# A change to a kernel

A Trainium2 kernel in Tile for eight cores. Each change is traced through the code before it is run; then its result is given, and at the end why.

## The inputs

From the reference program:

~~~python
D_MODEL = 1024
BATCH = 1
SEQ = 512
DEPTH = 1
GLA_HEADS = 4
GLA_QK = D_MODEL // 2
GLA_V = D_MODEL
GLA_DK = GLA_QK // GLA_HEADS
GLA_DV = GLA_V // GLA_HEADS
GLA_LOWRANK = 16
GLA_LOGIT_NORM = 16.0
HGRN_EXPAND = 128
HGRN_HEADS = D_MODEL // HGRN_EXPAND
HGRN_K = D_MODEL
HGRN_V = D_MODEL
HGRN_DV = HGRN_V // HGRN_HEADS
D_FF = ((8 * D_MODEL // 3 + 255) // 256) * 256
CONV_W = 3
CHUNK = 64
EPS = 1e-6
IN_SIZES = (GLA_QK, GLA_QK, GLA_V, GLA_V, GLA_LOWRANK,
            HGRN_K, HGRN_K, HGRN_V, HGRN_V, D_MODEL, D_MODEL)
D_IN = sum(IN_SIZES)
kernel_name = "hybrid_gla_hgrn2_convffn_adaln"
_drawn_inputs = setup_float32
def setup_float32(seed: int = 0) -> dict:
    key = jax.random.key(0)
    ks = jax.random.split(key, 20)
    def nrm(k, shape, scale):
        return jax.random.normal(k, shape, jnp.float32) * scale
    return {
        "x": nrm(ks[0], (BATCH, SEQ, D_MODEL), 1.0),
        "c": nrm(ks[1], (BATCH, D_MODEL), 1.0),
        "w_ada": nrm(ks[2], (DEPTH, D_MODEL, 6 * D_MODEL), 0.5 * D_MODEL ** -0.5),
        "b_ada": nrm(ks[3], (DEPTH, 6 * D_MODEL), 0.02),
        "norm_mix_w": 1.0 + nrm(ks[4], (DEPTH, D_MODEL), 0.02),
        "w_in": nrm(ks[5], (DEPTH, D_MODEL, D_IN), D_MODEL ** -0.5),
        "w_gk2": nrm(ks[6], (DEPTH, GLA_LOWRANK, GLA_QK), GLA_LOWRANK ** -0.5),
        "b_gk2": nrm(ks[7], (DEPTH, GLA_QK), 0.1),
        "gla_norm_w": 1.0 + nrm(ks[8], (DEPTH, GLA_DV), 0.02),
        "hgrn_lb": nrm(ks[9], (DEPTH + 1, HGRN_K), 0.1),
        "hgrn_norm_w": 1.0 + nrm(ks[10], (DEPTH, HGRN_DV), 0.02),
        "w_out": nrm(ks[11], (DEPTH, D_MODEL, D_MODEL), D_MODEL ** -0.5),
        "norm_ffn_w": 1.0 + nrm(ks[12], (DEPTH, D_MODEL), 0.02),
        "w_up": nrm(ks[13], (DEPTH, D_MODEL, 2 * D_FF), D_MODEL ** -0.5),
        "conv_w": nrm(ks[14], (DEPTH, CONV_W, 2 * D_FF), CONV_W ** -0.5),
        "conv_b": nrm(ks[15], (DEPTH, 2 * D_FF), 0.02),
        "w_down": nrm(ks[16], (DEPTH, D_FF, D_MODEL), D_FF ** -0.5),
        "final_norm_w": 1.0 + nrm(ks[17], (D_MODEL,), 0.02),
    }
def setup_float32(seed=0):
    import zlib
    import numpy as np
    out = dict(_drawn_inputs(seed))
    spreads = {}
    factors = {'b_ada': 2.736,
     'norm_mix_w': 8.0,
     'w_gk2': 2.728,
     'b_gk2': 8.0,
     'gla_norm_w': 27.145,
     'hgrn_lb': 8.0,
     'hgrn_norm_w': 22.985,
     'norm_ffn_w': 22.748,
     'conv_b': 21.99,
     'final_norm_w': 8.503}
    for name, (base, spread) in spreads.items():
        noise = np.random.default_rng([zlib.crc32(name.encode()), seed]).standard_normal(out[name].shape)
        drawn = base * np.exp(spread * noise) if base else spread * noise
        out[name] = __import__('jax').numpy.asarray(drawn.astype(out[name].dtype))
    for name, factor in factors.items():
        out[name] = (out[name] * factor).astype(out[name].dtype)
    return out
def setup_inputs():
    return {k: jnp.asarray(v).astype(jnp.bfloat16) for k, v in setup_float32(0).items()}
~~~

## The kernel

This version passes the check below.

~~~python
import numpy as np
import ml_dtypes
from concourse import mybir
import concourse.bass as bass
from concourse.alu_op_type import AluOpType as OP
BF = mybir.dt.bfloat16
F32 = mybir.dt.float32
ACT = mybir.ActivationFunctionType
AX = mybir.AxisListType
R8 = ("core_a", "core_b", "hbm")
R4 = ("core_a", "core_b")
EPS = 1e-6
OFF = dict(gq=0, gk=512, gv=1024, gg=2048, glr=3072, hq=3088, hf=4112, hi=5136, hg=6160, ma=7184, mb=8208)
def input_shard_spec():
    return {
        "c": (None, R8),
        "w_ada": (None, R8, None),
        "w_gk2": (None, None, R4),
        "b_gk2": (None, R4),
        "gla_norm_w": (None, "hbm"),
        "hgrn_lb": (None, R8),
    }
def kernel(tc, ins, outs):
    nc = tc.nc
    v, s, g, te = nc.vector, nc.scalar, nc.gpsimd, nc.tensor
    out = outs[0]
    NH, TN = 2, 256
    PC = ((0, 0, 32), (1, 0, 16), (1, 16, 16))
    pid = nc.sync.partition_id()
    ident_np = np.eye(128, dtype=np.float32).astype(ml_dtypes.bfloat16)
    pp_ = np.arange(128)[:, None] % 64
    mask_np = np.tile((np.arange(64)[None, :] >= pp_).astype(np.int16), (1, 4))
    sel_np = (np.arange(8)[:, None] // 2 == np.arange(8)[None, :] // 2).astype(np.float32) / 2
    ident_d = nc.inline_tensor(ident_np, name="c_ident")
    mask_d = nc.inline_tensor(mask_np, name="c_mask")
    sel_d = nc.inline_tensor(sel_np, name="c_sel")
    JM = ((0, 128), (1, 128), (2, 96))
    with tc.sbuf_pool(name="sb", bufs=1) as sb, tc.sbuf_pool(name="wk", bufs=1) as wk, \
            tc.psum_pool(name="ps", bufs=1) as ps, tc.manual_schedule(engines={
                mybir.EngineType.Activation, mybir.EngineType.SP, mybir.EngineType.DVE, mybir.EngineType.Pool, mybir.EngineType.PE}):
        def pj(name, shape=(128, 512), dt=F32):
            return ps.tile(list(shape), dt, name=name, tag="pj", bufs=3)
        def la(name, shape=(128, 512), dt=F32):
            return ps.tile(list(shape), dt, name=name, tag="la", bufs=2)
        def tl(name, shape, dt=F32, **kw):
            return sb.tile(list(shape), dt, name=name, **kw)
        def wt(name, shape, dt=F32, **kw):
            return wk.tile(list(shape), dt, name=name, **kw)
        c_sb = tl("c_sb", (128, 1), BF)
        c_act = tl("c_act", (128, 1), BF)
        wada = tl("wada", (128, 6144), BF, tag="wd")
        x_sb = tl("x_sb", (128, 4, 1024), BF, tag="xw")
        xo = tl("xo", (64, 1024), BF)
        xoT = tl("xoT", (128, 8, 64))
        hT = tl("hT", (128, 8, 512), BF)
        rowsA = tl("rowsA", (56, 128), BF)
        rowsB = tl("rowsB", (19, 128), BF)
        gt0 = tl("gt0", (1, 8))
        gt1 = tl("gt1", (1, 8))
        vec = tl("vec", (128, 80))
        cvr = tl("cvr", (8, 384), BF)
        cvv = tl("cvv", (128, 3, 8))
        ident = tl("ident", (128, 128), BF)
        mask = tl("mask", (128, 4, 64), mybir.dt.int16)
        rst = tl("rst", (128, 512))
        sel = tl("sel", (128, 8))
        wrow = tl("wrow", (128, 256), BF)
        one1024 = tl("one1024", (128, 128), BF)
        epsc = tl("epsc", (128, 1))
        wglr = tl("wglr", (128, 8, 32), BF)
        wgk0 = tl("wgk0", (16, 128), BF)
        wgs = tl("wgs", (128, 128), BF)
        whh = tl("whh", (128, 8, 2, 128), BF)
        wqk = tl("wqk", (128, 8, 2, 128), BF)
        wv = tl("wv", (128, 8, 2, 128), BF)
        wg = tl("wg", (128, 8, 4, 128), BF)
        wout = tl("wout", (128, 8, 1024), BF)
        wup = tl("wup", (128, 8, 2, 352), BF)
        adap = tl("adap", (128, 48))
        adag0 = tl("adag0", (128, 8, 16))
        adag1 = tl("adag1", (128, 8, 32))
        ada = tl("ada", (128, 48))
        ss = [tl(f"ss{h}", (128, 2)) for h in range(NH)]
        sx = [tl(f"sx{h}", (128, 2, 2)) for h in range(NH)]
        ssg = [tl(f"ssg{h}", (128, 8, 2)) for h in range(NH)]
        merged = [tl(f"merged{h}", (128, 8, 32), BF) for h in range(NH)]
        mg = [tl(f"mg{h}", (128, 8, 32), BF) for h in range(NH)]
        h2 = [[tl(f"h2{h}{i}", (128, 4, 32), BF) for i in range(2)] for h in range(NH)]
        H2 = [[tl(f"H2{h}{i}", (128, 8, 4, 32), BF) for i in range(2)] for h in range(NH)]
        hres = [tl(f"hres{h}", (128, 8, 32)) for h in range(NH)]
        hrs = [tl(f"hrs{h}", (128, 2, 8, 32), BF) for h in range(NH)]
        act = [[tl(f"act{p}{j}", (128, 8 * PC[p][2]), BF) for j in range(3)] for p in range(3)]
        pd = [[tl(f"pd{p}{q}", (128, 8, 4, PC[p][2]), BF) for q in range(2)] for p in range(3)]
        rv = [[tl(f"rv{p}{q}", (128, 8, 4, PC[p][2]), BF) for q in range(2)] for p in range(3)]
        fin = [tl(f"fin{h}", (128, 256), BF) for h in range(NH)]
        fin = [fin[0][:], fin[1][0:64], fin[1][64:128]]
        allt = [tl(f"allf{h}", (128, 8, 256), BF) for h in range(NH)]
        allf = [allt[0][:], allt[1][0:64], allt[1][64:128]]
        fmod = tl("fmod", (128, 8))
        gfb = tl("gfb", (128, 8), BF)
        identf = tl("identf", (128, 128))
        gfr = tl("gfr", (128, 1024), BF)
        shared = [adag0, adag1] + ssg + mg + H2[0] + H2[1] + rv[0] + rv[1] + rv[2] + allt
        with tc.collective(replica_groups=[list(range(8))], shared_outs=[t[:] for t in shared], sems=len(shared) + 4) as cc:
            semi = iter(cc.sems)
            def xchg(dst, src, **kw):
                sm = next(semi)
                n = cc.remote_dma_broadcast_einops(dst, src, remote_sem=sm, **kw)
                cc.wait_inc(sm, n, acquire=[dst])
            D = nc.sync.dma_start
            GD = nc.gpsimd.dma_start
            gate_i = [0]
            def gate(dep):
                i = gate_i[0]
                gate_i[0] += 1
                D(out=gt1[0:1, i:i + 1], in_=dep)
            D(out=c_sb[:], in_=ins["c"].rearrange("o p -> p o"))
            D(out=wada[:, 0:2048], in_=ins["w_ada"][0, :, 0:2048])
            D(out=rowsA[0:48, :], in_=ins["b_ada"][0].rearrange("(k p) -> k p", p=128))
            D(out=rowsA[48:56, :], in_=ins["norm_mix_w"][0].rearrange("(k p) -> k p", p=128))
            xr = ins["x"][0].rearrange("(a p) d -> p a d", p=128)
            for a in range(4):
                D(out=x_sb[:, a, :], in_=xr[:, a, :])
            W = ins["w_in"][0].rearrange("(k p) c -> p k c", p=128)
            GD(out=ident[:], in_=ident_d[:])
            g.memset(wglr[:], 0.0)
            GD(out=wgk0[:], in_=ins["w_gk2"][0])
            zz = tl("zz", (128, 128), BF)
            epsr = tl("epsr", (1, 128))
            oner = tl("oner", (1, 32))
            nhalf = tl("nhalf", (128, 1))
            g.memset(nhalf[:], -0.5)
            v.memset(epsr[:], EPS)
            v.memset(oner[:], 1.0)
            v.memset(cvr[:], 0.0)
            v.memset(zz[:], 0.0)
            v.memset(one1024[:], 1.0 / 1024)
            g.tensor_copy(identf[:], ident[:])
            v.memset(epsc[:], EPS)
            v.memset(wgs[:], 0.0)
            def warm(dep, n):
                pw = ps.tile([128, 512], F32, name="pw", tag="u", bufs=1)
                for _ in range(n):
                    te.matmul(pw[:], zz[:, 0:128], dep, start=True, stop=True)
            s.activation(c_act[:], c_sb[:], ACT.Silu)
            s.preload_act_table_set("natural_log_exp_and_others")
            rs = tl("rs", (128, 2, 4))
            lnx = tl("lnx", (128, 4))
            rstd = tl("rstd", (128, 4))
            pa = la("pa", (128, 16))
            for i in range(16):
                te.matmul(pa[:, i:i + 1], wada[:, i * 128:i * 128 + 128], c_act[:], start=True, stop=True)
            v.tensor_copy(adap[:, 0:16], pa[:])
            sm0 = next(semi)
            n0 = cc.remote_dma_broadcast_einops(adag0[:], adap[:, 0:16], remote_sem=sm0, repeat="R p f -> S p R f")
            g.tensor_copy(gt0[0:1, 0:1], adap[0:1, 0:1])
            GD(out=wglr[:, :, 0:16], in_=W[:, :, OFF["glr"]:OFF["glr"] + 16])
            gate(gt0[0:1, 0:1])
            cc.wait_inc(sm0, n0, acquire=[adag0[:]])
            pv = la("pv", (128, 80), BF)
            te.transpose(pv[:, 0:56], rowsA[:], ident[0:56, 0:56])
            dg = tl("dg", (128, 4, 128), BF)
            amod = tl("amod", (128, 8))
            PT = ("o", "la", "pj", "o", "la", "o", "la", "pj")
            pts = {}
            def x_sq(a):
                junk = wt("junk", (128, 1024), BF, tag="bd", bufs=2)
                s.activation(junk[:, 0:512], x_sb[:, a, 0:512], ACT.Square, accum_out=rs[:, 0, a:a + 1])
                v.scalar_tensor_tensor(junk[:, 512:1024], x_sb[:, a, 512:1024], 1.0, x_sb[:, a, 512:1024], op0=OP.mult, op1=OP.mult,
                                       accum_out=rs[:, 1, a:a + 1])
                v.tensor_tensor(rs[:, 0, a:a + 1], rs[:, 0, a:a + 1], rs[:, 1, a:a + 1], op=OP.add)
                if a < 3:
                    warm(x_sb[:, a, 0:512], 2)
            def x_rstd(a, n=1):
                s.activation(lnx[:, a:a + n], rs[:, 0, a:a + n], ACT.Ln, bias=epsc[:], scale=1.0 / 1024)
                s.activation(rstd[:, a:a + n], lnx[:, a:a + n], ACT.Exp, scale=-0.5)
            def x_dg(a):
                v.tensor_scalar(dg[:, a, :], ident[:], rstd[:, a:a + 1], None, op0=OP.mult)
            def x_pt(k, a):
                if k not in pts:
                    pts[k] = ps.tile([128, 512], F32, name="pt", tag=PT[k], bufs=dict(o=2, la=2, pj=3)[PT[k]])
                te.matmul(pts[k][:, a * 128:a * 128 + 128], x_sb[:, a, k * 128:k * 128 + 128], dg[:, a, :], start=True, stop=True)
            def x_ev(k):
                if k % 2 == 0:
                    v.tensor_scalar(hT[:, k, :], pts[k][:], amod[:, k:k + 1], ada[:, k:k + 1], op0=OP.mult, op1=OP.add)
                else:
                    s.activation(hT[:, k, :], pts[k][:], ACT.Identity, bias=ada[:, k:k + 1], scale=amod[:, k:k + 1])
            x_sq(0)
            x_sq(1)
            v.tensor_copy(vec[:, 0:56], pv[:, 0:56])
            x_rstd(0)
            x_sq(2)
            x_dg(0)
            x_sq(3)
            x_rstd(1, 2)
            x_rstd(3)
            x_dg(1)
            x_dg(2)
            v.tensor_reduce(ada[:, 0:16], adag0[:].rearrange("p r f -> p f r"), axis=AX.X, op=OP.add)
            v.tensor_tensor(ada[:, 0:16], ada[:, 0:16], vec[:, 0:16], op=OP.add)
            x_dg(3)
            v.scalar_tensor_tensor(amod[:], ada[:, 8:16], 1.0, vec[:, 48:56], op0=OP.add, op1=OP.mult)
            g.memset(rst[:], 1.0)
            g.memset(rst[:].rearrange("p (n u) -> p n u", u=64)[:, :, 0], 0.0)
            KK = [wt(f"KK{h}", (128, 2, 4, 128), BF) for h in range(NH)]
            scm = [wt(f"scm{h}", (128, 4, 128), BF) for h in range(NH)]
            for h in range(NH):
                g.memset(KK[h][:, :, :, 32:64], 0.0)
                g.memset(scm[h][:], 0.0)
            phf = pj("phf")
            phq = pj("phq")
            def hk(k, w, dst):
                te.matmul(dst[:], whh[:, k, w, :], hT[:, k, :], start=k == 0, stop=k == 7)
            for a in range(4):
                for k in range(5):
                    x_pt(k, a)
            warm(x_sb[:, 3, 0:512], 1)
            head = (pid // 2) * 128
            own = pid * 128
            cof = pid * 352
            def wl(dst, n, off):
                D(out=dst, in_=W[:, :, bass.ds(OFF[n] + off, 128)])
            wl(whh[:, :, 1, :], "hf", own)
            wl(whh[:, :, 0, :], "hq", own)
            D(out=rowsB[0:1, :], in_=ins["b_gk2"][:, :])
            D(out=rowsB[1:3, :], in_=ins["hgrn_lb"][:, :])
            D(out=rowsB[3:11, :], in_=ins["norm_ffn_w"][0].rearrange("(k p) -> k p", p=128))
            D(out=rowsB[11:19, :], in_=ins["final_norm_w"].rearrange("(k p) -> k p", p=128))
            wl(wqk[:, :, 1, :], "gk", head)
            wl(wqk[:, :, 0, :], "gq", head)
            wl(wv[:, :, 0, :], "gv", own)
            wl(wv[:, :, 1, :], "hi", own)
            for i, n in enumerate(("gg", "hg", "ma", "mb")):
                wl(wg[:, :, i, :], n, own)
            D(out=mask[:].rearrange("p a c -> p (a c)"), in_=mask_d[:])
            D(out=sel[:], in_=sel_d[bass.ds(pid, 1), :].broadcast_to([128, 8]))
            D(out=wrow[:, 0:128], in_=ins["gla_norm_w"][:, :].broadcast_to([128, 128]))
            D(out=wrow[:, 128:256], in_=ins["hgrn_norm_w"][:, :].broadcast_to([128, 128]))
            for a in range(2):
                D(out=wada[:, 2048 + a * 2048:4096 + a * 2048], in_=ins["w_ada"][0, :, 2048 + a * 2048:4096 + a * 2048])
            wdn = tl("wdn", (128, 4, 1024), BF, tag="xw")
            D(out=cvr[0:6, 0:352], in_=ins["conv_w"][0].rearrange("s (g c) -> (s g) c", g=2)[:, bass.ds(cof, 352)])
            D(out=cvr[6:8, 0:352], in_=ins["conv_b"][0].rearrange("(g c) -> g c", g=2)[:, bass.ds(cof, 352)])
            D(out=xo[0:32, :], in_=ins["x"][0, bass.ds(pid * 32, 32), :])
            for a in range(2):
                D(out=xo[32 + a * 16:48 + a * 16, :], in_=ins["x"][0, bass.ds(pid * 16 + 256 + a * 128, 16), :])
            wor = ins["w_out"][0].rearrange("(k p) d -> p k d", p=128)
            for k in range(0, 8, 2):
                D(out=wout[:, k:k + 2, :], in_=wor[:, k:k + 2, :])
            wur = ins["w_up"][0].rearrange("(k p) (g c) -> p k g c", p=128, g=2)
            def load_wup(k0, k1):
                for k in range(k0, k1, 2):
                    for gi in range(2):
                        D(out=wup[:, k:k + 2, gi, :], in_=wur[:, k:k + 2, gi, bass.ds(cof, 352)])
            load_wup(0, 2)
            for k in range(5):
                x_ev(k)
            for k in range(8):
                hk(k, 1, phf)
                if k < 3:
                    for a in range(4):
                        x_pt(k + 5, a)
                    x_ev(k + 5)
            s.preload_act_table_set("silu_and_others")
            pvb = la("pvb", (128, 20), BF)
            te.transpose(pvb[:, 0:19], rowsB[:], ident[0:19, 0:19])
            pg = la("pg")
            for k in range(8):
                jj = k % 4
                te.matmul(pg[32 * jj:32 * jj + 32, :], wglr[:, k, :], hT[:, k, :], start=k < 4, stop=k >= 4, tile_position=(0, 32 * jj))
            for k in range(8):
                hk(k, 0, phq)
            v.tensor_copy(vec[:, 72:75], pvb[:, 0:3])
            v.tensor_copy(vec[:, 56:72], pvb[:, 3:19])
            lbt = tl("lbt", (128, 6))
            v.tensor_tensor(lbt[:, 0:1], vec[:, 73:74], vec[:, 74:75], op=OP.subtract)
            s.activation(lbt[:, 1:2], lbt[:, 0:1], ACT.Tanh, scale=0.5)
            v.tensor_scalar(lbt[:, 2:3], lbt[:, 1:2], -0.25, 0.25, op0=OP.mult, op1=OP.add)
            v.tensor_scalar(lbt[:, 3:4], lbt[:, 1:2], 0.25, 0.75, op0=OP.mult, op1=OP.add)
            v.tensor_scalar(lbt[:, 4:5], lbt[:, 1:2], 0.25, -0.25, op0=OP.mult, op1=OP.add)
            bgk = tl("bgk", (128, 1))
            v.tensor_scalar(bgk[:], vec[:, 72:73], 1.0 / 16, None, op0=OP.mult)
            for j in range(4):
                v.tensor_scalar(wgs[32 * j:32 * j + 16, :], wgk0[:], 1.0 / 16, None, op0=OP.mult)
            def proj(dst, w):
                for k in range(8):
                    te.matmul(dst, w[:, k, :], hT[:, k, :], start=k == 0, stop=k == 7)
            glr = wt("glr", (128, 512), BF)
            pk = la("pk")
            th = wt("th", (128, 512))
            qs = wt("qs", (128, 512), BF)
            ab = wt("ab", (128, 512))
            mn = wt("mn", (128, 512))
            key = wt("key", (128, 512), BF)
            s.activation(th[:], phf[:], ACT.Tanh, scale=0.5)
            s.activation(qs[:], phq[:], ACT.Silu)
            s.preload_act_table_set("natural_log_exp_and_others")
            LG = wt("LG", (128, 2, 512))
            b = wt("b", (128, 2, 512))
            s.activation(LG[:, 1, :], th[:], ACT.Ln, bias=lbt[:, 3:4], scale=lbt[:, 2:3])
            v.tensor_copy(glr[:], pg[:])
            te.matmul(pk[:], wgs[:], glr[:], start=True, stop=True)
            v.tensor_scalar(key[:], th[:], lbt[:, 4:5], lbt[:, 2:3], op0=OP.mult, op1=OP.add)
            v.tensor_scalar(mn[:], pk[:], bgk[:], 0.0, op0=OP.add, op1=OP.min)
            s.activation(ab[:], pk[:], ACT.Abs, bias=bgk[:])
            s.activation(ab[:], ab[:], ACT.Exp, scale=-16.0)
            s.activation(ab[:], ab[:], ACT.Ln, bias=1.0)
            v.tensor_tensor_scan(b[:, 1, :], rst[:], LG[:, 1, :], 0.0, op0=OP.mult, op1=OP.add)
            vv = wt("vv", (128, 4, 256), BF)
            pvs = []
            def vvcp(a2):
                s.activation(vv[:, a2 * 2:a2 * 2 + 2, :], pvs[a2][:], ACT.Copy)
            pgk = ps.tile([128, 512], F32, name="pgk", tag="o", bufs=2)
            proj(pgk[:], wqk[:, :, 1, :])
            pgq = ps.tile([128, 512], F32, name="pgq", tag="o", bufs=2)
            proj(pgq[:], wqk[:, :, 0, :])
            for a2 in range(2):
                pvv = pj("pvv", (128, 2, 256))
                for a in range(2):
                    t0 = (a2 * 2 + a) * 128
                    for k in range(8):
                        te.matmul(pvv[:, a, :], hT[:, k, t0:t0 + 128], wv[:, k].rearrange("p g c -> p (g c)"), start=k == 0, stop=k == 7)
                pvs.append(pvv)
            e1 = wt("e1", (128, 2, 512), BF)
            e2 = wt("e2", (128, 2, 512), BF)
            qq = [wt(f"qq{h}", (128, 2, TN), BF) for h in range(NH)]
            kkf = [wt(f"kkf{h}", (128, 2, TN), BF) for h in range(NH)]
            qe = [wt(f"qe{h}", (128, 2, TN), BF) for h in range(NH)]
            kd = [wt(f"kd{h}", (128, 2, TN), BF) for h in range(NH)]
            ex = wt("ex", (128, 2, 48))
            sc_ = 128.0 ** -0.5
            def decay(hd):
                bh = b[:, hd, :]
                b4 = bh.rearrange("p (n u) -> p n u", u=32)
                bc = bh.rearrange("p (n u) -> p n u", u=64)
                bd = wt("bd", (128, 16, 32), bufs=2)
                v.tensor_tensor(bd[:], b4, b4[:, :, 15:16].broadcast_to([128, 16, 32]), op=OP.subtract)
                sm = wt("sm", (128, 48), bufs=2)
                g.tensor_copy(sm[:, 0:16], b4[:, :, 15])
                g.tensor_tensor(sm[:, 16:32].rearrange("p (n u) -> p n u", u=2),
                                bc[:, :, 63:64].broadcast_to([128, 8, 2]), bc[:, :, 15:48:32], op=OP.subtract)
                g.tensor_tensor(sm[:, 32:40], bc[:, :, 47], bc[:, :, 15], op=OP.subtract)
                g.tensor_copy(sm[:, 40:48], bc[:, :, 63])
                bdf = bd[:].rearrange("p n u -> p (n u)")
                s.activation(e2[:, hd, :], bdf, ACT.Exp, scale=-1.0)
                s.activation(e1[:, hd, :], bdf, ACT.Exp)
                s.activation(ex[:, hd, :], sm[:], ACT.Exp)
            def scaled_a(hd, h):
                cs = slice(h * TN, h * TN + TN)
                kh, qh, K = kkf[h][:, hd, :], qq[h][:, hd, :], KK[h]
                v.tensor_tensor(kh, (key if hd else pgk)[:, cs], e2[:, hd, cs], op=OP.mult)
                kk4 = kh.rearrange("p (n u) -> p n u", u=64)
                g.tensor_copy(K[:, hd, :, 0:32], kk4[:, :, 0:32])
                g.tensor_copy(K[:, hd, :, 96:128], kk4[:, :, 32:64])
                v.scalar_tensor_tensor(qh, (qs if hd else pgq)[:, cs], sc_, e1[:, hd, cs], op0=OP.mult, op1=OP.mult)
            def scaled_b(hd, h):
                exh = ex[:, hd, :]
                kh, qh, K = kkf[h][:, hd, :], qq[h][:, hd, :], KK[h]
                kk4 = kh.rearrange("p (n u) -> p n u", u=64)
                v.tensor_tensor(K[:, hd, :, 64:96], kk4[:, :, 0:32], exh[:, 32 + 4 * h:36 + 4 * h].unsqueeze(2).broadcast_to([128, 4, 32]), op=OP.mult)
                v.tensor_tensor(kd[h][:, hd, :].rearrange("p (n u) -> p n u", u=32), kh.rearrange("p (n u) -> p n u", u=32),
                                exh[:, 16 + 8 * h:24 + 8 * h].unsqueeze(2).broadcast_to([128, 8, 32]), op=OP.mult)
                (g if h else v).tensor_tensor(qe[h][:, hd, :].rearrange("p (n u) -> p n u", u=32), qh.rearrange("p (n u) -> p n u", u=32),
                                exh[:, 8 * h:8 * h + 8].unsqueeze(2).broadcast_to([128, 8, 32]), op=OP.mult)
            def scaled(hd, h):
                scaled_a(hd, h)
                scaled_b(hd, h)
            decay(1)
            g.tensor_scalar(wrow[:], wrow[:], 0.5, None, op0=OP.mult)
            vvcp(0)
            v.scalar_tensor_tensor(LG[:, 0, :], ab[:], -1.0 / 16, mn[:], op0=OP.mult, op1=OP.add)
            v.tensor_tensor_scan(b[:, 0, :], rst[:], LG[:, 0, :], 0.0, op0=OP.mult, op1=OP.add)
            decay(0)
            vvcp(1)
            s.preload_act_table_set("silu_and_others")
            scaled(1, 0)
            scaled(0, 0)
            def ada2_send():
                pb = la("pb", (128, 32))
                for i in range(32):
                    te.matmul(pb[:, i:i + 1], wada[:, 2048 + i * 128:2048 + i * 128 + 128], c_act[:], start=True, stop=True)
                v.tensor_copy(adap[:, 16:48], pb[:])
                xchg(adag1[:], adap[:, 16:48], repeat="R p f -> S p R f")
            S = {}
            G = [wt(f"G{h}", (128, 2, 256), BF) for h in range(NH)]
            def attn_a(h):
                pkt = la("pkt", (128, 2, 2, 128), BF)
                kdT = wt("kdT", (128, 2, 2, 128), BF, bufs=2)
                for hd in (1, 0):
                    for a in range(2):
                        te.transpose(pkt[:, hd, a, :], kd[h][:, hd, a * 128:a * 128 + 128], ident[:])
                psc = la("psc", (128, 2, 2, 64))
                for hd in (1, 0):
                    for c in range(4):
                        q0 = 64 * (c % 2)
                        te.matmul(psc[q0:q0 + 64, hd, c // 2, 0:32], KK[h][:, hd, c, 0:64], qq[h][:, hd, c * 64:c * 64 + 32], start=True, stop=True)
                        te.matmul(psc[q0:q0 + 64, hd, c // 2, 32:64], KK[h][:, hd, c, 64:128], qq[h][:, hd, c * 64 + 32:c * 64 + 64], start=True, stop=True)
                s.activation(kdT[:], pkt[:], ACT.Copy)
                sch = scm[h]
                for q0 in (0, 64):
                    v.copy_predicated(sch[q0:q0 + 64, :, q0:q0 + 64], mask[q0:q0 + 64], psc[q0:q0 + 64].rearrange("p a b c -> p (a b) c"))
                return kdT
            def attn_b(h, kdT, fill):
                sch = scm[h]
                oT = ps.tile([128, 2, 2, 128], F32, name="oT", tag="o", bufs=2)
                oTs[h] = oT
                U = [ps.tile([128, 4, 128], F32, name="U", tag="u", bufs=1), la("U1", (128, 4, 128))]
                for c in range(4):
                    for hd in (1, 0):
                        q0, ga = 64 * (c % 2), h * 2 + c // 2
                        te.matmul(U[c % 2][:, hd * 2 + c // 2, :], kdT[q0:q0 + 64, hd, c // 2, :], vv[q0:q0 + 64, ga, hd * 128:hd * 128 + 128], start=True, stop=True)
                for c in range(4):
                    for hd in (1, 0):
                        q0, gc, a = 64 * (c % 2), h * 4 + c, c // 2
                        prev = S.get((hd, gc))
                        dst = oT[q0:q0 + 64, a, hd, :]
                        te.matmul(dst, sch[:, hd * 2 + a, q0:q0 + 64], vv[:, h * 2 + a, hd * 128:hd * 128 + 128], start=True, stop=prev is None)
                        if prev is not None:
                            te.matmul(dst, qe[h][:, hd, c * 64:c * 64 + 64], prev[:], start=False, stop=True)
                        if gc < 7:
                            nx = tl(f"S{hd}{gc + 1}", (128, 128), BF)
                            u_ = U[c % 2][:, hd * 2 + a, :]
                            if prev is None:
                                s.activation(nx[:], u_, ACT.Copy)
                            else:
                                v.scalar_tensor_tensor(nx[:], prev[:], ex[:, hd, 40 + gc:41 + gc], u_, op0=OP.mult, op1=OP.add)
                            S[(hd, gc + 1)] = nx
                            yield
                    fill()
            sgs = {}
            def gates_mm(a):
                pgt = pj("pgt")
                sgs[a] = [pgt]
                for k in range(8):
                    te.matmul(pgt[:], hT[:, k, a * 128:a * 128 + 128], wg[:, k].rearrange("p g c -> p (g c)"), start=k == 0, stop=k == 7)
                    yield
            def gates_act(a):
                pgt = sgs[a][0]
                sg = wt("sg", (128, 256), BF, bufs=4)
                tm = wt("tm", (128, 256), BF, bufs=4)
                s.activation(sg[:], pgt[:, 0:256], ACT.Silu)
                s.activation(tm[:], pgt[:, 256:512], ACT.Tanh, scale=0.5)
                g.tensor_tensor(sg[:], sg[:], wrow[:], op=OP.mult)
                sgs[a] = [sg, tm]
            def gates_g(a):
                sg, tm = sgs[a]
                v.scalar_tensor_tensor(G[a // 2][:, a % 2, :], tm[:], 1.0, sg[:], op0=OP.add, op1=OP.mult)
            def run(*gens):
                gens = list(gens)
                while gens:
                    for q in list(gens):
                        try:
                            next(q)
                        except StopIteration:
                            gens.remove(q)
            def filler(gen, n):
                def f():
                    for _ in range(n):
                        next(gen, None)
                return f
            def stats(h, oT):
                for hd in (0, 1):
                    for a in range(2):
                        jq = wt("jq", (128, 128), BF, bufs=2)
                        s.activation(jq[:], oT[:, a, hd, :], ACT.Square, accum_out=sx[h][:, 1, a:a + 1] if hd else ss[h][:, a:a + 1])
                xchg(ssg[h][:], ss[h][:], repeat="R p f -> S p R f")
            def merge(h, oT):
                s8 = wt("s8", (128, 8, 2), bufs=2)
                rr = wt("rr", (128, 2, 2), bufs=2)
                v.tensor_tensor(s8[:], ssg[h][:], sel[:].unsqueeze(2).broadcast_to([128, 8, 2]), op=OP.mult)
                yield
                v.tensor_reduce(sx[h][:, 0, :], s8[:].rearrange("p r f -> p f r"), axis=AX.X, op=OP.add)
                if h == 0:
                    v.tensor_scalar(sx[h][:], sx[h][:], 1.0 / 128, EPS, op0=OP.mult, op1=OP.add)
                    g.tensor_tensor(rr[:], sx[h][:], nhalf[:].unsqueeze(2).broadcast_to([128, 2, 2]), op=OP.pow)
                else:
                    s.activation(rr[:], sx[h][:], ACT.Ln, bias=epsc[:], scale=1.0 / 128)
                    s.activation(rr[:], rr[:], ACT.Exp, scale=-0.5)
                yield
                pm = la("pm", (128, 2, 128), BF)
                m1 = [wt("m1", (128, 128), BF, bufs=2) for _ in range(2)]
                m2 = [wt("m2", (128, 128), BF, bufs=2) for _ in range(2)]
                for a in range(2):
                    v.scalar_tensor_tensor(m2[a][:], oT[:, a, 1, :], rr[:, 1, a:a + 1], G[h][:, a, 128:256], op0=OP.mult, op1=OP.mult)
                    yield
                    v.scalar_tensor_tensor(m1[a][:], oT[:, a, 0, :], rr[:, 0, a:a + 1], G[h][:, a, 0:128], op0=OP.mult, op1=OP.mult)
                    yield
                for a in range(2):
                    v.tensor_tensor(m1[a][:], m1[a][:], m2[a][:], op=OP.add)
                    te.transpose(pm[:, a, :], m1[a][:], ident[:])
                yield
                if h == 0:
                    v.tensor_copy(merged[h][:].rearrange("p r t -> p (r t)"), pm[:].rearrange("p a t -> p (a t)"))
                else:
                    v.tensor_copy(merged[h][:].rearrange("p r (a t) -> p r a t", a=2), pm[:].rearrange("p a (r t) -> p r a t", r=8))
                xchg(mg[h][:], merged[h][:], rearrange="R p S t -> S p R t")
                yield
            def bc8(ap, n):
                return ap.unsqueeze(2).broadcast_to([128, 8, n])
            def ada2_recv():
                v.tensor_reduce(ada[:, 16:48], adag1[:].rearrange("p r f -> p f r"), axis=AX.X, op=OP.add)
                v.tensor_tensor(ada[:, 16:48], ada[:, 16:48], vec[:, 16:48], op=OP.add)
                v.tensor_copy(gfb[:], ada[:, 40:48])
                v.scalar_tensor_tensor(fmod[:], ada[:, 32:40], 1.0, vec[:, 56:64], op0=OP.add, op1=OP.mult)
            def xo_conv():
                px = la("px", (128, 8, 64), BF)
                for k in range(8):
                    te.transpose(px[:, k, :], xo[:, k * 128:k * 128 + 128], ident[0:64, 0:64])
                s.activation(xoT[:], px[:], ACT.Copy)
                pc = la("pc", (128, 3, 8), BF)
                for j in range(3):
                    te.transpose(pc[:, j, :], cvr[:, j * 128:j * 128 + 128], ident[0:8, 0:8])
                s.activation(cvv[:], pc[:], ACT.Copy)
            pys = {}
            def post_mm(h):
                py = la("py", (128, 8, 32))
                pys[h] = py
                for j in range(8):
                    for r in range(8):
                        te.matmul(py[:, j, :], wout[:, r, j * 128:j * 128 + 128], mg[h][:, r, :], start=r == 0, stop=r == 7)
            def post(h, fill=lambda: None):
                py = pys[h]
                hr = hres[h][:]
                tmp = wt("tmp", (128, 8, 32), tag="y", bufs=2)
                v.tensor_tensor(tmp[:], py[:], bc8(ada[:, 16:24], 32), op=OP.mult)
                yield
                v.tensor_tensor(hr, tmp[:], xoT[:, :, h * 32:h * 32 + 32], op=OP.add)
                yield
                sq2 = wt("sq2", (128, 8, 32), BF, tag="sq3", bufs=2)
                s.activation(sq2[:], hr, ACT.Square)
                pq = la("pq", (128, 32))
                for j in range(8):
                    te.matmul(pq[:], one1024[:], sq2[:, j, :], start=j == 0, stop=j == 7)
                yield
                hA = wt("hA", (128, 8, 32), bufs=2)
                v.tensor_tensor(hA[:], hr, bc8(fmod[:], 32), op=OP.mult)
                fill()
                r2 = wt("r2", (128, 32), bufs=2)
                s.activation(r2[:], pq[:], ACT.Ln, bias=epsc[:])
                s.activation(r2[:], r2[:], ACT.Exp, scale=-0.5)
                for i in (0, 4):
                    v.tensor_tensor(hA[:, i:i + 4], hA[:, i:i + 4], r2[:].unsqueeze(1).broadcast_to([128, 4, 32]), op=OP.mult)
                yield
                for i in (0, 1):
                    v.tensor_tensor(h2[h][i][:], hA[:, 4 * i:4 * i + 4], ada[:, 24 + 4 * i:28 + 4 * i].unsqueeze(2).broadcast_to([128, 4, 32]), op=OP.add)
                    xchg(H2[h][i][:].rearrange("p r k t -> p r (k t)"), h2[h][i][:].rearrange("p k t -> p (k t)"), repeat="R p f -> S p R f")
                yield
            ub = {}
            pus, cah = {}, {}
            PEC = {(p, j): ((), (0,), ((), (0,), (0, 1))[j])[p] for p in range(3) for j in range(3)}
            def cw(j, gi, si):
                return cvv[0:JM[j][1], j, si * 2 + gi:si * 2 + gi + 1]
            dgws = []
            def diag_w(n, pool=False):
                if not dgws:
                    dgws.append(tl("dgw", (128, 18, 128), BF, tag="wd"))
                    dgws.append(iter(range(18)))
                for _ in range(n):
                    i = next(dgws[1])
                    j, gi, si = i // 6, i // 3 % 2, i % 3
                    sc = cvv[:, j, si * 2 + gi:si * 2 + gi + 1]
                    if pool:
                        g.tensor_scalar(dgws[0][:, i, :], ident[:], sc, None, op0=OP.mult)
                    else:
                        s.activation(dgws[0][:, i, :], ident[:], ACT.Copy, scale=sc)
            def up(p, j, mid=lambda: None):
                m = JM[j][1]
                h, t0, tn = PC[p]
                pu = pus[(p, j)] = pj("pu", (128, 2, 8 * tn))
                for i in range(2):
                    for gi in range(2):
                        for k in range(4 * i, 4 * i + 4):
                            te.matmul(pu[0:m, gi, :], wup[:, k, gi, j * 128:j * 128 + m], H2[h][i][:, :, k % 4, t0:t0 + tn],
                                      start=k == 0 and gi == 0, stop=k == 7 and gi == 1)
                        if (i, gi) == (1, 0):
                            mid()
            def conv(p, j, hook=lambda: None, fill=lambda: None):
                m, n = JM[j][1], 8 * PC[p][2]
                pu = pus[(p, j)]
                u = ub[(p, j)] = tl(f"ub{p}{j}", (128, 2, n + 2), BF)
                if p == 0:
                    g.memset(u[0:m, :, 0:2], 0.0)
                else:
                    pn = 8 * PC[p - 1][2]
                    g.tensor_copy(u[0:m, :, 0:2], ub[(p - 1, j)][0:m, :, pn:pn + 2])
                cas = cah[(p, j)] = [None if gi in PEC[(p, j)] else wt(f"ca{n}", (128, n), BF, bufs=4) for gi in range(2)]
                if 0 in PEC[(p, j)]:
                    s.activation(u[0:m, :, 2:n + 2], pu[0:m], ACT.Copy)
                else:
                    s.activation(u[0:m, 0, 2:n + 2], pu[0:m, 0, :], ACT.Copy)
                    s.activation(cas[0][0:m], pu[0:m, 0, :], ACT.Identity, bias=cw(j, 0, 3), scale=cw(j, 0, 2))
                    s.activation(u[0:m, 1, 2:n + 2], pu[0:m, 1, :], ACT.Copy)
                hook()
                if 1 not in PEC[(p, j)]:
                    g.tensor_scalar(cas[1][0:m], u[0:m, 1, 2:n + 2], cw(j, 1, 2), cw(j, 1, 3), op0=OP.mult, op1=OP.add)
                for gi in range(2):
                    if gi in PEC[(p, j)]:
                        continue
                    for si in (1, 0):
                        v.scalar_tensor_tensor(cas[gi][0:m], u[0:m, gi, si:si + n], cw(j, gi, si), cas[gi][0:m], op0=OP.mult, op1=OP.add)
                        fill()
            def conv_pe(p, j):
                m, n = JM[j][1], 8 * PC[p][2]
                for gi in PEC[(p, j)]:
                    for si in range(3):
                        te.matmul(pus[(p, j)][0:m, gi, :], dgws[0][0:m, j * 6 + gi * 3 + si, 0:m], ub[(p, j)][0:m, gi, si:si + n], start=si == 0, stop=si == 2)
            def ffn_act(p, j):
                m, n = JM[j][1], 8 * PC[p][2]
                sl = wt(f"sl{n}", (128, n), BF, bufs=2)
                pu, cas = pus[(p, j)], cah[(p, j)]
                if cas[0] is None:
                    s.activation(sl[0:m], pu[0:m, 0, :], ACT.Silu, bias=cw(j, 0, 3))
                else:
                    s.activation(sl[0:m], cas[0][0:m], ACT.Silu)
                if cas[1] is None:
                    v.scalar_tensor_tensor(act[p][j][0:m, :], pu[0:m, 1, :], cw(j, 1, 3), sl[0:m], op0=OP.add, op1=OP.mult)
                else:
                    v.tensor_tensor(act[p][j][0:m, :], sl[0:m], cas[1][0:m], op=OP.mult)
            pps = {}
            def down_mm(p, js):
                n = 8 * PC[p][2]
                ni = 512 // n
                if p not in pps:
                    pps[p] = [ps.tile([128, ni, n], F32, name="pp", tag=tg, bufs=nb)
                              for tg, nb in (("o", 2), ("o", 2), ("u", 1), ("pj", 3))[0:8 // ni]]
                for j in js:
                    m = JM[j][1]
                    for jd in range(8):
                        i = jd % ni
                        te.matmul(pps[p][jd // ni][:, i, :], wdn[0:m, j, jd * 128:jd * 128 + 128], act[p][j][0:m, :],
                                  start=j == 0 and i == 0, stop=j == 2 and i == ni - 1)
            def down_x(p):
                def send(q):
                    xchg(rv[p][q][:].rearrange("p r i t -> p r (i t)"), pd[p][q][:].rearrange("p r i t -> p r (i t)"),
                         rearrange="R p S f -> S p R f")
                if p:
                    for q in range(2):
                        src = pps[p][q][:].rearrange("p i (r t) -> p r i t", r=8)
                        if q and p == 2:
                            v.tensor_copy(pd[p][q][:], src)
                        else:
                            s.activation(pd[p][q][:], src, ACT.Copy)
                        send(q)
                    return
                for q in range(4):
                    dst = pd[p][q // 2][:, :, (q % 2) * 2:(q % 2) * 2 + 2, :]
                    src = pps[p][q][:].rearrange("p i (r t) -> p r i t", r=8)
                    if q % 2:
                        v.tensor_copy(dst, src)
                        send(q // 2)
                    else:
                        s.activation(dst, src, ACT.Copy)
            pdn = {}
            def after_send(i):
                g.memset(gt0[0:1, i:i + 1], 0.0)
                gate(gt0[0:1, i:i + 1])
            def load_wdn():
                D(out=wdn[:, 0:2, :], in_=ins["w_down"][0, bass.ds(cof, 256), :].rearrange("(j p) d -> p j d", p=128))
                D(out=wdn[0:96, 2, :], in_=ins["w_down"][0, bass.ds(cof + 256, 96), :])
            pgf = []
            def gf_mm():
                for q in range(2):
                    pgf.append(pj("pgf", (128, 512)))
                    for i in range(4):
                        te.matmul(pgf[q][:, i * 128:i * 128 + 128], gfb[:, q * 4 + i:q * 4 + i + 1].broadcast_to([128, 128]), ident[:], start=True, stop=True)
                        yield
            def gf_copy(q):
                s.activation(gfr[:, q * 512:q * 512 + 512], pgf[q][:], ACT.Copy)
            def gf_scale():
                for j, m in JM:
                    v.tensor_tensor(wdn[0:m, j, :], wdn[0:m, j, :], gfr[0:m, :], op=OP.mult)
                    yield
            def final_res(p):
                h, t0, tn = PC[p]
                py = pj("pdn", (128, 8, tn)) if p != 1 else ps.tile([128, 8, tn], F32, name="pdn", tag="u", bufs=1)
                pdn[p] = py
                for i in range(2):
                    te.matmul(py[:], ident[:], hrs[h][:, i, :, t0:t0 + tn], start=i == 0, stop=False)
            def res_split(h):
                g.tensor_copy(hrs[h][:, 0], hres[h][:])
                g.tensor_tensor(hrs[h][:, 1], hres[h][:], hrs[h][:, 0], op=OP.subtract)
            def final_mm(p):
                py = pdn[p]
                for q in range(2):
                    for r in range(8):
                        te.matmul(py[:, 4 * q:4 * q + 4, :], ident[:], rv[p][q][:, r, :, :], start=False, stop=q == 1 and r == 7)
            r3s = {}
            def final(p):
                h, t0, tn = PC[p]
                py = pdn[p]
                n = 4 * tn
                yb = wt(f"yb{tn}", (128, 2, tn, 4), BF, bufs=1)
                sq3 = wt(f"sq{tn}", (128, 8, tn), BF, tag="sq3" if tn == 32 else "sq16", bufs=2 if tn == 32 else 1)
                s.activation(sq3[:], py[:], ACT.Square)
                v.tensor_tensor(yb[:].rearrange("p i t q -> p q i t"), py[:].rearrange("p (q i) t -> p q i t", i=2),
                                vec[:, 64:72].rearrange("p (q i) -> p q i", i=2).unsqueeze(3).broadcast_to([128, 4, 2, tn]), op=OP.mult)
                yield
                pq = la("pq3", (n, tn))
                if p < 2:
                    te.matmul(pq[:], epsr[:, 0:n], oner[:, 0:tn], start=True, stop=False)
                for j in range(8):
                    te.matmul(pq[:], one1024[:, 0:n], sq3[:, j, :], start=p == 2 and j == 0, stop=j == 7)
                pf = la("pf", (n, 2, 128))
                for i in range(2):
                    te.matmul(pf[:, i, :], yb[:, i].rearrange("p t q -> p (t q)"), ident[:], start=True, stop=True)
                r3 = r3s[p] = wt("r3", (128, 2), bufs=2)
                jr = wt("jr", (128, 32), bufs=2)
                v.scalar_tensor_tensor(jr[0:n, 0:tn], pq[:], 1.0, tsel[0:n, 0:tn], op0=OP.mult, op1=OP.mult, accum_out=r3[0:n, 0:1])
                if p == 2:
                    s.activation(r3[0:n, 0:1], r3[0:n, 0:1], ACT.Ln, bias=epsc[0:n])
                    s.activation(r3[0:n, 1:2], r3[0:n, 0:1], ACT.Exp, scale=-0.5)
                else:
                    g.tensor_tensor(r3[0:n, 1:2], r3[0:n, 0:1], nhalf[0:n], op=OP.pow)
                yield
                v.tensor_scalar(fin[p], pf[:].rearrange("p i d -> p (i d)"), r3[0:n, 1:2], None, op0=OP.mult)
                yield
                for c in (0, 2 * tn):
                    xchg(allf[p][c:c + 2 * tn, :, :], fin[p][c:c + 2 * tn, :], repeat="R p f -> S p R f")
                row = (0, 256, 384)[p]
                for c, q in ((0, D), (2 * tn, nc.scalar.dma_start if p == 2 else D)):
                    if p == 0 and c:
                        yield
                    q(out=out[0, row:row + 8 * tn, :].rearrange("(r t) (q d) -> (t q) r d", r=8, q=4)[c:c + 2 * tn], in_=allf[p][c:c + 2 * tn, :, :])
                yield
            oTs = {}
            gen = {a: gates_mm(a) for a in range(4)}
            def gchain():
                for a in range(4):
                    yield from gen[a]
                    gates_act(a)
            gg = gchain()
            filler(gg, 5)()
            scaled_a(0, 1)
            kdT0 = attn_a(0)
            filler(gg, 3)()
            run(attn_b(0, kdT0, filler(gg, 2)))
            scaled(1, 1)
            scaled_b(0, 1)
            gates_g(0)
            stats(0, oTs[0])
            kdT1 = attn_a(1)
            filler(gg, 3)()
            ada2_send()
            after_send(1)
            load_wup(2, 8)
            b1 = attn_b(1, kdT1, filler(gg, 2))
            mr0 = merge(0, oTs[0])
            filler(b1, 5)()
            filler(mr0, 2)()
            run(b1)
            gates_g(1)
            filler(mr0, 5)()
            stats(1, oTs[1])
            filler(gg, 5)()
            run(mr0)
            run(gg)
            xo_conv()
            s.preload_act_table_set("natural_log_exp_and_others")
            after_send(2)
            load_wdn()
            ada2_recv()
            run(gf_mm())
            warm(hT[:, 0, :], 4)
            post_mm(0)
            gates_g(2)
            gates_g(3)
            mr1 = merge(1, oTs[1])
            filler(mr1, 6)()
            diag_w(5, True)
            p0 = post(0)
            next(p0)
            warm(hT[:, 0, :], 2)
            next(mr1)
            next(p0)
            run(mr1)
            diag_w(2, True)
            filler(p0, 2)()
            tsel = tl("tsel", (128, 32))
            run(p0)
            diag_w(6, True)
            gf_copy(0)
            gf_copy(1)
            diag_w(5)
            warm(hT[:, 0, :], 6)
            post_mm(1)
            v.tensor_reduce(tsel[:], identf[:].rearrange("p (t q) -> p t q", q=4), axis=AX.X, op=OP.add)
            gs = gf_scale()
            next(gs)
            p1 = post(1)
            filler(p1, 2)()
            up(0, 0, mid=lambda: next(p1))
            run(p1)
            run(gs)
            s.preload_act_table_set("silu_and_others")
            conv(0, 0)
            up(0, 1)
            conv(0, 1, lambda: ffn_act(0, 0))
            res_split(0)
            up(0, 2)
            conv(0, 2, lambda: ffn_act(0, 1))
            res_split(1)
            up(1, 0)
            down_mm(0, (0,))
            conv(1, 0)
            ffn_act(0, 2)
            up(1, 1)
            conv_pe(1, 0)
            down_mm(0, (1,))
            conv(1, 1, lambda: ffn_act(1, 0))
            up(1, 2)
            conv_pe(1, 1)
            down_mm(0, (2,))
            conv(1, 2, lambda: (ffn_act(1, 1), down_x(0)))
            up(2, 0)
            conv_pe(1, 2)
            conv(2, 0, lambda: ffn_act(1, 2))
            down_mm(1, (0, 1))
            final_res(0)
            final_mm(0)
            f0 = final(0)
            next(f0)
            up(2, 1)
            conv_pe(2, 0)
            filler(f0, 2)()
            conv(2, 1, lambda: ffn_act(2, 0))
            down_mm(1, (2,))
            down_x(1)
            next(f0)
            up(2, 2)
            conv_pe(2, 1)
            conv(2, 2, lambda: ffn_act(2, 1))
            final_res(1)
            down_mm(2, (0,))
            conv_pe(2, 2)
            ffn_act(2, 2)
            down_mm(2, (1,))
            final_res(2)
            final_mm(1)
            f1 = final(1)
            next(f1)
            down_mm(2, (2,))
            down_x(2)
            next(f1)
            gate(r3s[1][0:1, 0:1])
            run(f0)
            s.preload_act_table_set("natural_log_exp_and_others")
            run(f1)
            final_mm(2)
            run(final(2))
~~~

## The check

Each version is built for the chip and then run in the instruction-level simulator with its race detector on. The run must end, and the outputs must be finite and agree with the reference within bounds. A version can fail by a data race, a semaphore race, a deadlock, NaN or inf, wrong values, a read of memory that it has not written, or a refusal by the build. The simulator fills memory that was never written with NaN and refuses most reads of bytes that still belong to an earlier tile. Tile gives a tile its slot at its first write; tiles of one tag take their slots in the order in which the code first writes them, while other ready work may be reordered; a deadlock over slots is found when the kernel is built. The race detector takes semaphore waits and drains, with what follows from them, as order. Queue order serves between TensorE's matmuls and transposes, except in the row-tile case below; on another engine it does not order a compute instruction's write after an earlier compute instruction's read, whatever the distance. It also counts as data races, when nothing orders them, two engines on one PSUM bank and 32-partition quadrant, reads included; two matmuls from different row tiles of one tiling mode into one bank and quadrant; and two Pool instructions in which different Q7 cores both read or both write the same 16 partitions, the cores being counted from each operand's start partition. A wait on an engine's compute instruction covers its earlier compute instructions. Most reads of SBUF or PSUM bytes last written under another tensor's name are refused, padding included.

## Change 1, to the kernel above

~~~diff
--- before.py
+++ after.py
@@ -760,23 +760,23 @@
             load_wdn()
             ada2_recv()
             run(gf_mm())
-            warm(hT[:, 0, :], 4)
             post_mm(0)
             gates_g(2)
             gates_g(3)
             mr1 = merge(1, oTs[1])
-            filler(mr1, 6)()
+            filler(mr1, 2)()
             diag_w(5, True)
             p0 = post(0)
             next(p0)
             warm(hT[:, 0, :], 2)
             next(mr1)
             next(p0)
-            run(mr1)
-            diag_w(2, True)
+            filler(mr1, 3)()
             filler(p0, 2)()
+            next(mr1)
             tsel = tl("tsel", (128, 32))
             run(p0)
+            run(mr1)
             diag_w(6, True)
             gf_copy(0)
             gf_copy(1)
~~~

### Trace

1. The diff has one hunk, in the schedule tail.
 - `warm(hT[:, 0, :], 4)` before `post_mm(0)` is removed: four dummy matmuls into PSUM tag "u".
 - `filler(mr1, 6)()` becomes `filler(mr1, 2)()`: merge(1) advances less before `post(0)` starts.
 - `run(mr1)` becomes `filler(mr1, 3)()`, with `next(mr1)` after `filler(p0, 2)()` and `run(mr1)` after `run(p0)`. This touches tag "la" (pm, pq) and the order of `next(semi)`.
 - `diag_w(2, True)` is removed: two Pool writes into `dgw`, tag "wd".

2. Yields of `merge` for h=1: 1 after s8, 2 after rr, 3 after m2[0], 4 after m1[0], 5 after m2[1], 6 after m1[1], 7 after the transposes, 8 after the xchg. Old schedule: 6, then 7, then the rest. New: 2, then 3, then 4 to 6, then 7, then `run` for the xchg. All stages still run in order. G[1] is completed by `gates_g(2)` and `gates_g(3)` before the first use, and the xchg still comes before `post_mm(1)`, which reads mg[1].

3. Yields of `post(0)`: 1 tmp, 2 hr, 3 pq, 4 hA and r2, 5 h2 with its sends. The new calls give 1, 2, then 3 and 4, then `run`. `py` is read only at stage 1, and `pys[0]` exists from `post_mm(0)`.

4. Can tag "la" (two slots) close a cycle? First writes were py(0), pm, pq, py(1); they are now py(0), pq, pm, py(1). pq follows `pc`, whose reader is the ACT copy to `cvv`, issued long before. pm needs py(0)'s slot, freed by `tmp` on DVE, which is issued earlier. py(1) needs pq's slot, whose reader is `s.activation(r2[:], pq[:], ACT.Ln...)`, issued before pm's transposes. Every release precedes its waiter in the code, so no cycle appears.

5. Does the new semaphore order mix exchanges? H2[0][0] and H2[0][1] now take theirs before mg[1]. Each `xchg` calls `next(semi)` once and uses that semaphore for both the broadcast and its wait; all cores run the same code, so the numbering agrees. The count of exchanges is unchanged.

6. Does the removed `warm` carry an order? `pw` is written and never read, and `zz` and `hT` stay intact. The "u" slot just passes to the next user. Nothing consumed is lost.

7. Is `dgw` still filled? `diag_w` draws from `iter(range(18))`, one index per call step. Before: 5 + 2 + 6 + 5 = 18, indices 0 to 17. After: `diag_w(5, True)` writes 0 to 4, `diag_w(6, True)` 5 to 10, `diag_w(5)` 11 to 15. That is 16 blocks; no other call to `diag_w` appears. Indices 16 and 17 are left out.

8. Are blocks 16 and 17 read? Index i gives j = i // 6 = 2, gi = i // 3 % 2 = 1, si = 1 and 2. The consumer is `dgws[0][0:m, j * 6 + gi * 3 + si, 0:m]` for gi in `PEC[(p, j)]`. For p=2 the entry is `((), (0,), (0, 1))[j]`, so (2, 2) gives (0, 1). `conv_pe(2, 2)` is called. Its gi=1 trips read 12+3+0 = 15 (written), 16 and 17 (never written), on partitions 0 to 95. The first trips, gi=0, read 12, 13 and 14, all written. (2, 1) reads only 6 to 8, and for p=1 gi=0 alone is read: 0 to 2, 6 to 8, 12 to 14. So only `conv_pe(2, 2)` meets the hole.

9. What do those bytes hold? `dgw` shares tag "wd" with `wada`, so its one slot follows `wada`. Blocks 16 and 17 lie at bytes 4096 to 4607 per partition. `wada` is 12288 bytes per partition, and its first load, columns 0 to 2047, ends at byte 4096; bytes from 4096 on come from the later `wada` load. These bytes were last written under `wada`'s name, and the check refuses such a read instead of returning NaN.

10. Weighing: the reordering of merge and post closes by the stage counts and slot releases above. The lost `diag_w(2, True)` is certain on every schedule: the matmul with si=1, gi=1 in `conv_pe(2, 2)` reads block 16, which still holds `wada` bytes. The forecast is a refused read of another tile's data, ahead of any wrong value downstream.

Verdict before the run: it reads memory that it has not written, or goes out of bounds (chance of passing: 3 in 100).

### Result

The version read memory that it had not written, or went out of bounds.

~~~text
concourse.bass_interp.WorkerFailure: Worker process crashed during simulation: 1 (exit code 1), 2 (exit code 1), 3 (exit code 1), 4 (exit code 1), 5 (exit code 1), 6 (exit code 1), 7 (exit code 1), 8 (exit code 1)
Worker 1 raised RuntimeError: Attempt to read data for sbuf tensor dgw_950 (id: 177) accessed memory that's potentially conflicting with
- wada_109 (line 46, id: 8)
(The other workers' errors are in this exception's `raised`, and on stderr.)
~~~

## Trying a fix

Steps 7 to 9 found it: the refused tensor dgw_950 is `dgw`, and wada_109 is `wada`, the earlier tile of tag "wd". Blocks 16 and 17 lack writers since `diag_w(2, True)` went. Two more Pool blocks in the later call supply them and keep the reordering.

~~~diff
--- before.py
+++ after.py
@@ -778,5 +778,5 @@
             run(p0)
             run(mr1)
-            diag_w(6, True)
+            diag_w(8, True)
             gf_copy(0)
             gf_copy(1)
~~~

The calls now draw 5, 8 and 5 blocks, 18 in all, exactly what the iterator holds. Pool again writes 0 to 12 and ACT 13 to 17, so `conv_pe(2, 2)` finds every block under `dgw`'s name. The remaining risk is a fault of the new merge and post order that the refusal hid; the stage order and the releases speak against it. Chance of passing: 91 in 100.

The patched version passed the check.

The run confirms that 5 + 8 + 5 = 18 blocks cure the fault, and that the new merge and post order passes the check; no chip ran the patched version. No wait was added. The two blocks return to Pool, later than before the change, and the reordering and the removed `warm` stay, so nothing of the change's order is given up. Raising the later `diag_w(5)` to 7 would fill the same hole on ACT.

## Why change 1 failed

`diag_w` takes its block indices from one iterator, `iter(range(18))`, so its calls must together draw as many blocks as `conv_pe` reads up to. Before the change 5 + 2 + 6 + 5 gave 18, which protected the last two matmuls of `conv_pe(2, 2)`.

By the code, a chip would be harmed too: those matmuls would take `w_ada` values as weights and give wrong convolution sums (not run).

The trace in hindsight. The forecast of a refused read was right. Steps 7 to 9 decided it and hold: the count of 16, the reads by `conv_pe(2, 2)`, and the tag shared by the two tiles.

The result settles that the stale bytes are refused under the earlier tile's name. The patched version keeps the reordered merge and post calls and the removed `warm`, so the doubts closed in steps 4 to 6 raise nothing in the check. No step rested on left-out lines.

To carry over. When a change removes or moves a call that draws from a shared iterator, add up the remaining counts and compare the indices written with the highest index that a consumer reads, above all where the buffer reuses another tile's slot.
